# A change to a kernel

A Trainium2 kernel in Tile. Each change is traced through the code before it is run; then its result is given, and at the end why.

## The inputs

From the reference program:

~~~python
D_MODEL = 1024
BATCH = 1
SEQ = 256
DEPTH = 1
CHUNK = 64
N_MEM = 256
N_BRANCH = 4
MIX_W = D_MODEL // 2
CONV_WIDTH = 31
GLA_H = 4
GLA_DK = MIX_W // (2 * GLA_H)
GLA_DV = MIX_W // GLA_H
GLA_LOWRANK = 16
GLA_TAU = 16.0
SB_DH = 64
SB_H = MIX_W // SB_DH
SB_BLOCK = 128
LRU_BLOCKS = 8
LRU_BW = MIX_W // LRU_BLOCKS
LRU_CONV = 4
LRU_C = 8.0
MEM_H = 4
MEM_DH = D_MODEL // MEM_H
N_EXPERTS = 32
TOP_K = 4
MOE_FF = D_MODEL
SWIGLU_LIMIT = 7.0
SWIGLU_ALPHA = 1.702
MOE_BLOCK = 128
LN_EPS = 1e-5
DEEPNORM_ALPHA = (2 * DEPTH) ** 0.25
DEEPNORM_BETA = (8 * DEPTH) ** -0.25
IN_SIZES = (MIX_W, MIX_W,
            GLA_H * GLA_DK, GLA_H * GLA_DK, GLA_H * GLA_DV, GLA_H * GLA_DV, GLA_LOWRANK,
            SB_H * SB_DH, SB_H * SB_DH, SB_H * SB_DH,
            MIX_W, MIX_W,
            N_BRANCH * D_MODEL)
IN_COLS = sum(IN_SIZES)
SPLIT_POINTS = tuple(int(v) for v in np.cumsum(IN_SIZES)[:-1])
kernel_name = "hybrid_streaming_encoder_deepnorm_moe"
~~~

The reference program's inputs, by name, type and shape:

~~~text
x: float32 [1, 256, 1024]
mem: float32 [1, 256, 1024]
ln0_g: float32 [1024]
ln0_b: float32 [1024]
w_in: float32 [1, 1024, 9232]
b_in: float32 [1, 9232]
conv_a_w: float32 [1, 31, 512]
conv_a_b: float32 [1, 512]
ln_a_g: float32 [1, 512]
ln_a_b: float32 [1, 512]
gla_wa2: float32 [1, 16, 256]
gla_ba: float32 [1, 256]
gla_norm_g: float32 [1, 128]
conv_d_w: float32 [1, 4, 512]
conv_d_b: float32 [1, 512]
lru_wa: float32 [1, 8, 64, 64]
lru_ba: float32 [1, 512]
lru_wx: float32 [1, 8, 64, 64]
lru_bx: float32 [1, 512]
lru_lambda: float32 [1, 512]
w_branch: float32 [1, 4, 512, 1024]
w_out: float32 [1, 1024, 1024]
b_out: float32 [1, 1024]
ln1_g: float32 [1, 1024]
ln1_b: float32 [1, 1024]
ca_wq: float32 [1, 1024, 1024]
ca_wk: float32 [1, 1024, 1024]
ca_wv: float32 [1, 1024, 1024]
ca_wo: float32 [1, 1024, 1024]
ln2_g: float32 [1, 1024]
ln2_b: float32 [1, 1024]
router_w: float32 [1, 1024, 32]
router_b: float32 [1, 32]
moe_w1: float32 [1, 32, 1024, 2048]
moe_b1: float32 [1, 32, 2048]
moe_w2: float32 [1, 32, 1024, 1024]
moe_b2: float32 [1, 32, 1024]
ln3_g: float32 [1, 1024]
ln3_b: float32 [1, 1024]
~~~

## The kernel

This version passes the check below. Parts that the changes do not touch are left out, as marked.

~~~python
from contextlib import ExitStack
import concourse.bass as bass
import concourse.tile as tile
from concourse import mybir
from concourse._compat import with_exitstack
F32 = mybir.dt.float32
F32R = mybir.dt.float32r
BF16 = mybir.dt.bfloat16
I32 = mybir.dt.int32
AF = mybir.ActivationFunctionType
ALU = mybir.AluOpType
AX = mybir.AxisListType
ET = mybir.EngineType
PSUM = bass.MemoryType.PSUM
P = 128
D = 1024
T = 256
# ... lines 18 to 28 stand in the diff
GATE_ALPHA = 1.702
LIMIT = 7.0
NEG = -1.0e30
BIG = 1024.0
_COLS = {}
_n = 0
for _name, _w in (("b0", 20), ("b1", 52), ("blr", 1), ("ln0g", 8), ("ln0b", 8), ("caw", 124), ("cab", 4),
                  ("lnag", 4), ("lnab", 4), ("gba", 2), ("gng", 1), ("cdw", 16), ("cdb", 4), ("lba", 4),
                  ("lbx", 4), ("lam", 4), ("ln1g", 8), ("ln1b", 8), ("ln2g", 8), ("ln2b", 8)):
    _COLS[_name] = _n
    _n += _w
NCOL = _n
@with_exitstack
def hybrid_layer_kernel(ctx: ExitStack, tc: tile.TileContext, t, dbg=None):
    nc = tc.nc
    V, A, G, PE, S = nc.vector, nc.scalar, nc.gpsimd, nc.tensor, nc.sync
    ctx.enter_context(tc.manual_schedule())
    def dump(name, ap):
        if dbg and name in dbg:
            S.dma_start(dbg[name], ap)
    xrow = t["x"].rearrange("b (n p) d -> p (b n) d", p=P)
    cp = ctx.enter_context(tc.tile_pool(name="consts", bufs=1))
    slots = {}
    def open_ring(names, **kw):
        pool = ctx.enter_context(tc.tile_pool(name="ring_" + names[0], bufs=1, reuse_waits="tile", **kw))
        slots.update((n, pool) for n in names)
    def slot(where, shape, name, dt=F32):
        return slots[where].tile(shape, dt, tag=where, name=name)
    open_ring(["m", "raw0", "raw1", "hi0", "hi1", "hi2", "lo0", "lo1", "lo2"])
    pre = ctx.enter_context(ExitStack())
    pmm = pre.enter_context(tc.tile_pool(name="pmm", bufs=2, space=PSUM, reuse_waits="tile"))
    pax = pre.enter_context(tc.tile_pool(name="pax", bufs=2, space=PSUM, reuse_waits="tile"))
    pzs = ExitStack()
    pz = pzs.enter_context(tc.tile_pool(name="pz", bufs=4, space=PSUM, side="right", reuse_waits="tile"))
# ... lines 63 to 69 left out
    cols = cp.tile([P, NCOL], F32, name="cols")
    def col(name, j=0, rows=P):
        o = _COLS[name] + j
        return cols[:rows, o:o + 1]
    def bias_col(c):
        return col("b0", c // P) if c < 2560 else col("b1", (c - 2576) // P)
    ident = cp.tile([P, P], F32, name="ident")
    G.memset(ident, 0.0)
    G.affine_select(out=ident, in_=ident, compare_op=ALU.not_equal, fill=1.0, base=0, pattern=[[-1, P]],
                    channel_multiplier=1)
    eps = cp.tile([P, 1], F32, name="eps")
    G.memset(eps, EPS)
    def aggr(pool, st, tag):
        mv = pool.tile([P, 2], F32, tag=tag + "mv", name=tag + "mv", bufs=2)
        V.bn_aggr(mv, st)
        rstd = pool.tile([P, 1], F32, tag=tag + "rs", name=tag + "rs", bufs=2)
        A.activation(rstd, mv[:, 1:2], AF.Sqrt, bias=eps)
        return mv[:, 0:1], rstd
    def norm(x, mean, rstd):
        V.reciprocal(rstd, rstd)
        V.tensor_scalar(x, x, mean, rstd, ALU.subtract, ALU.mult)
# ... lines 91 to 93 left out
    def mm3(out, wa, xa, ks, first=True, last=True):
# ... lines 95 to 101 left out
    class Unit:
# ... lines 103 to 105 left out
        def load(self):
            where = "m" if self.i == 2 else f"raw{(self.i - (self.i > 2)) % 2}"
# ... lines 108 to 125 left out
    chains, conv, heavy = [], [None], []
# ... lines 127 to 146 left out
    def step(n=1):
        for _ in range(n):
            i = st_["done"]
            prime(i + 3, i + 2)
            advance()
            prime(i + 4, i + 3)
            r = queue[i].run(queue[i].w)
            next(r)
            advance()
            for _ in r:
                pass
            st_["done"] += 1
    def cm(ps, j, w, x, k, off=0):
# ... lines 160 to 167 left out
    def psum():
        pool, tag = pms[pmi[0] % len(pms)]
        pmi[0] += 1
        return pool.tile([P, 2, T], F32, tag=tag, name="ps_mm")
    def to_cm(xn, n, dst, g, b, alloc=None):
        for q in range(2):
            ps = alloc() if alloc else pax.tile([P, 4, P], F32, tag="ax", name="ps_tr")
            for j in range(4):
                k = 4 * q + j
                PE.transpose(ps[:, j, :], xn[:, k * P:(k + 1) * P], ident)
            for j in range(4):
                k = 4 * q + j
                o = dst[:, k, n * P:(n + 1) * P]
                if q:
                    V.tensor_scalar(o, ps[:, j, :], col(g, k), col(b, k), ALU.mult, ALU.add)
                else:
                    A.activation(o, ps[:, j, :], AF.Identity, bias=col(b, k), scale=col(g, k))
# ... lines 185 to 205 left out
    def eva_g(q):
        def f(ps):
            sg = ttile(ap, 512, "a_sg").rearrange("p (b t) -> p b t", b=2)
# ... lines 209 to 213 left out
    def ttile(pool, n, tag, bufs=None, dt=F32):
# ... lines 215 to 239 left out
    to_cm(xt[1], 1, hTf, "ln0g", "ln0b", lambda: pz.tile([P, 4, P], F32, tag="z", name="ps_tr"))
# ... lines 241 to 253 left out
    G.affine_select(out=ntri, in_=nones, compare_op=ALU.is_ge, fill=0.0, base=0, pattern=[[-1, P]],
                    channel_multiplier=1)
# ... lines 256 to 259 left out
    for j in (0, 2):
        G.affine_select(out=zmask[:, j, :], in_=zmask[:, j, :], compare_op=ALU.is_gt, fill=NEG, base=0,
                        pattern=[[1, P]], channel_multiplier=-1)
    cmaskf = bp.tile([P, P], F32, name="cmaskf")
    G.memset(cmaskf, 1.0)
    G.affine_select(out=cmaskf, in_=cmaskf, compare_op=ALU.is_ge, fill=0.0, base=0, pattern=[[1, P]],
                    channel_multiplier=-1)
# ... lines 267 to 308 left out
        ps_m = pax.tile([P, T], F32, tag="ax", name="ps_am")
# ... lines 310 to 315 left out
        ps_m = pax.tile([P, T], F32, tag="ax", name="ps_av")
# ... lines 317 to 334 left out
    tcp = xc_.enter_context(tc.tile_pool(name="br_c", bufs=1, reuse_waits="tile"))
# ... lines 336 to 392 left out
                ps = pax.tile([P, T], F32, tag="ax", name="ps_yc")
# ... lines 394 to 402 left out
    tb = xs.enter_context(tc.tile_pool(name="br_b", bufs=1, side="right", reuse_waits="tile"))
    b16, e1, e2, e3 = (ttile(tb, 512, n) for n in ("b16", "e1", "e2", "e3"))
# ... lines 405 to 413 left out
        ps_l = pax.tile([16, T], F32, tag="ax", name="ps_lr")
# ... lines 415 to 419 left out
        ps_x = pax.tile([P, 2, T], F32, tag="ax", name="ps_ga")
# ... lines 421 to 426 left out
        A.activation(e2, e2, AF.Exp, scale=-1.0)
        A.activation(e2, e2, AF.Ln, bias=1.0)
# ... lines 429 to 432 left out
        b3 = b16.rearrange("p (c s) -> p c s", s=64)
        V.tensor_tensor(e3.rearrange("p (c s) -> p c s", s=64), b3[:, :, 63:64].to_broadcast([P, 8, 64]), b3, ALU.subtract)
        A.activation(e1, b16, AF.Exp, scale=1.0 / 16.0)
        A.activation(e2, b16, AF.Exp, scale=-1.0 / 16.0)
        A.activation(e3, e3, AF.Exp, scale=1.0 / 16.0)
# ... lines 438 to 460 left out
    def chain_b():
# ... lines 462 to 466 left out
            ps = pax.tile([P, 4, P], F32, tag="ax", name="ps_st")
# ... lines 468 to 478 left out
        ps = pax.tile([P, 4, P], F32, tag="ax", name="ps_ke")
# ... lines 480 to 488 left out
            ps = pax.tile([P, 2, P], F32, tag="ax", name="ps_kv")
# ... lines 490 to 501 left out
        for n in range(NT):
            for par in range(2):
                hr = slice(par * 64, par * 64 + 64)
                ps = pax.tile([P, 2, P], F32, tag="ax", name="ps_o")
                for j in range(2):
                    h = 2 * j + par
                    PE.matmul(ps[:, j, :], st[:, n, h, :], vb[:, n, h * P:(h + 1) * P], start=True, stop=False,
                              skip_group_check=True)
# ... lines 510 to 545 left out
    td = xs.enter_context(tc.tile_pool(name="br_d", bufs=1, side="right", reuse_waits="tile"))
# ... lines 547 to 563 left out
    def chain_d():
# ... lines 565 to 574 left out
        A.activation(l_e, l_e, AF.Exp, scale=-1.0)
# ... lines 576 to 591 left out
        t2 = xd2.enter_context(tc.tile_pool(name="br_d2", bufs=1, reuse_waits="tile"))
        dr, di, th = (b4(ttile(t2, 4 * T, n)) for n in ("d_r", "d_i", "d_th"))
        ri = (dr, di)
        for m in range(2):
            for q in range(2):
                ps = psum()
                for j in range(2):
                    c = 2 * q + j
                    for par in range(2):
                        rows = slice(par * 64, (par + 1) * 64)
                        PE.matmul(ps[rows, j, :], lru[rows, m, c, :], xc[rows, c, :], start=True, stop=True,
                                  skip_group_check=True)
# ... lines 604 to 619 left out
        A.activation(th, th, AF.Sqrt, scale=-1.0)
# ... lines 621 to 645 left out
            g = ap.tile([P, 2, T], F32, tag="gate", name="gate", bufs=4)
# ... lines 647 to 715 left out
    pm4 = pm4s.enter_context(tc.tile_pool(name="pm4", bufs=4, space=PSUM, side="right", reuse_waits="tile"))
# ... lines 717 to 725 left out
    p3 = small.enter_context(tc.tile_pool(name="p3", bufs=1, side="right", reuse_waits="tile"))
# ... lines 727 to 781 left out
    def unit_v(q):
        def run(w):
# ... lines 784 to 788 left out
            v_done.append(q)
        queue.append(Unit(t["ca_wv"][q], KD, 256, run))
    def half(ps, n, w, ks, first, last):
        sl = slice(n * P, (n + 1) * P)
        mm3(ps, (lambda i: oT[0][:, i, sl], lambda i: oT[1][:, i, sl]),
            (lambda i: w[0][:, i, :], lambda i: w[1][:, i, :]), ks, first, last)
    def eva_o(q, n, ps):
        sl = slice(q * 256, (q + 1) * 256)
        V.scalar_tensor_tensor(h[:, n, sl], h[:, n, sl], ALPHA, ps, ALU.mult, ALU.add)
        V.bn_stats(st2[n][:, q, :], h[:, n, sl])
    def unit_o(q):
        def run(w):
            ps = [psum()[:, 0, :] for _ in range(NT)]
            if q == 0:
                half(ps[0], 0, w, range(6), True, False)
                yield
                half(ps[1], 1, w, range(6), True, False)
                for n in range(NT):
                    half(ps[n], n, w, range(6, 8), False, True)
                    eva_o(q, n, ps[n])
            elif q == 1:
                for n in range(NT):
                    half(ps[n], n, w, range(8), True, True)
                    eva_o(q, n, ps[n])
                    if n == 0:
                        yield
# ... lines 815 to 829 stand in the diff
    unit_k(0)
    for q in range(4):
        unit_out(q)
    for q in range(1, 4):
        unit_k(q)
    for q in range(4):
        unit_q(q)
# ... lines 837 to 840 left out
    chains.append(chain_a())
    chains.append(chain_mem())
    until(NMIX)
    assert not chains, chains
    dump("merged", merged)
    br.close()
    open_ring(["k", "v", "ah", "al", "e1", "e2", "b"])
    rt = ctx.enter_context(tc.tile_pool(name="routing", bufs=1, reuse_waits="tile"))
    merged_x = (slot("ah", [P, KD, T], "merged_hi", F32R), slot("al", [P, KD, T], "merged_lo", F32R))
    for q in range(4):
        sl = slice(2 * q, 2 * q + 2)
# ... lines 852 to 858 stand in the diff
    for kind in GROUPS:
        groups.append([(free_ranks[c].pop(0), c) for c in KINDS[kind]])
    assert not any(free_ranks.values()), free_ranks
# ... lines 862 to 876 stand in the diff
            e = index[r]
        return t[name][bass.ds(e, 1), rows, :].rearrange("o p c -> (o p) c")
    def load_experts(n):
        while loaded[0] < min(n, len(stream)):
            where = ring_order[loaded[0]]
            which, r, k = stream[loaded[0]]
            loaded[0] += 1
            if which == 0:
# ... lines 885 to 897 stand in the diff
    ones32 = p3.tile([P, NE], F32, name="ones32")
    iota = rt.tile([P, T + FB], F32, name="iota")
    aident = rt.tile([P, P], F32, name="aident")
# ... lines 901 to 913 stand in the diff
        G.memset(ones32, 1.0)
        G.iota(iota, pattern=[[1, T + FB]], base=-int(BIG), channel_multiplier=0, allow_small_or_imprecise_dtypes=True)
        G.memset(aident, 0.0)
        G.affine_select(out=aident, in_=aident, compare_op=ALU.not_equal, fill=ALPHA, base=0, pattern=[[-1, P]],
                        channel_multiplier=1)
        G.iota(tie[:, :NE], pattern=[[-1, NE]], base=NE - 1, channel_multiplier=0, allow_small_or_imprecise_dtypes=True)
        G.iota(tie[:, NE:], pattern=[[0, 1]], base=NE - 1, channel_multiplier=-1, allow_small_or_imprecise_dtypes=True)
        G.iota(ecol[:, 0:1], pattern=[[0, 1]], base=0, channel_multiplier=1, allow_small_or_imprecise_dtypes=True)
        for j in range(4):
# ... lines 923 to 937 stand in the diff
                sl = slice(q * D, (q + 1) * D)
                A.copy(b1s[:rows, sl], b1f[:rows, sl])
# ... lines 940 to 945 stand in the diff
    hf = slot("f", [P, KD, T], "h1T_f")
    g1, b1 = bcast("ln1_g"), bcast("ln1_b")
    def chain_ln1():
        mr = [aggr(p3, st1[n], "l1") for n in range(NT)]
        for n in range(NT):
            norm(h[:, n, :], *mr[n])
        yield
        to_cm(h[:, 0, :], 0, hf, "ln1g", "ln1b")
        yield
        to_cm(h[:, 1, :], 1, hf, "ln1g", "ln1b")
# ... lines 956 to 962 left out
    chains.append(chain_ln1())
    step(3)
    qT = slot("m", [P, KD, T], "qT")
    v_done = []
    oT = []
    def chain_att(hd):
        yield
        pr = p3.tile([P, NT, T], F32, tag="pr", name="pr", bufs=4)
        ps = pax.tile([P, NT, T], F32, tag="ax", name="ps_sc")
# ... lines 972 to 974 left out
        mx_ = p3.tile([P, NT], F32, tag="mx", name="mx", bufs=2)
        sm = p3.tile([P, NT], F32, tag="sm", name="sm", bufs=2)
        V.tensor_reduce(mx_, ps, AX.X, ALU.max, negate=True)
        for n in range(NT):
            A.activation(pr[:, n, :], ps[:, n, :], AF.Exp, bias=mx_[:, n:n + 1], accum_out=sm[:, n:n + 1])
        V.reciprocal(sm, sm)
        V.tensor_tensor(pr, pr, sm[:, :, None].to_broadcast([P, NT, T]), ALU.mult)
        while hd not in v_done:
            yield
        pt = p3.tile([P, 2, T], F32, tag="pt", name="pt", bufs=2)
        ps = pax.tile([P, 2, T], F32, tag="ax", name="ps_pt")
        for n in range(NT):
            for m in range(2):
                PE.transpose(ps[:, m, n * P:(n + 1) * P], pr[:, n, m * P:(m + 1) * P], ident)
        V.tensor_copy(pt, ps)
        yield
        if not oT:
            oT.extend([slot("ah", [P, KD, T], "oT_hi", F32R), slot("al", [P, KD, T], "oT_lo", F32R)])
        ps = pax.tile([P, 2, T], F32, tag="ax", name="ps_ov")
        for j in range(2):
            for m in range(2):
                PE.matmul(ps[:, j, :], vm[:, m, (2 * hd + j) * P:(2 * hd + j + 1) * P], pt[:, m, :], start=m == 0, stop=m == 1)
        sl = slice(2 * hd, 2 * hd + 2)
        split(ps, oT[0][:, sl, :], oT[1][:, sl, :])
    step(4)
    load_experts(3)
    step(4)
    load_experts(5)
# ... lines 1003 to 1021 stand in the diff
    kg = rt.tile([P, 2, NT, NE], F32, name="kg")
    kgT = rt.tile([P, 2 * T], F32, name="kgT")[96:]
# ... lines 1024 to 1038 stand in the diff
        V.tensor_scalar(eq, lg, thr, None, ALU.is_equal)
        V.tensor_scalar(nd, m8[:, 0:4], thr, None, ALU.is_equal)
        V.tensor_reduce(sm, nd, AX.X, ALU.add)
        yield
# ... lines 1043 to 1052 stand in the diff
            PE.matmul(ps, onesb, mskb[:, 0, :], start=True, stop=False)
        PE.matmul(ps, tri, mskb[:, n, :], start=n == 0, stop=True)
        V.scalar_tensor_tensor(key[:, n, :], m, -BIG, ps, ALU.mult, ALU.add)
    def gates_of(n, m, ex):
        s2 = r("s2", 1)
# ... lines 1058 to 1075 stand in the diff
            for cap in sorted({c for _, c in group}, reverse=True):
                rs = [r for r, c in group if c == cap]
                w = len(rs) * cap
                V.tensor_tensor(sg[:, n, c0:c0 + w].rearrange("p (e s) -> p e s", s=cap),
                                iota[:, None, :cap].to_broadcast([P, len(rs), cap]),
                                key[:, n, rs[0]:rs[-1] + 1, None].to_broadcast([P, len(rs), cap]), ALU.is_equal)
# ... lines 1082 to 1108 stand in the diff
    for n in range(NT):
# ... lines 1110 to 1124 stand in the diff
    over = p3.tile([1, NE], F32, name="over")
    novr = p3.tile([1, 1], F32, name="novr")
# ... lines 1127 to 1147 stand in the diff
                      skip_group_check=True)
    small.close()
    pre.close()
    open_ring(["n"], side="right")
    mp = ctx.enter_context(tc.tile_pool(name="moe", bufs=1, side="right", reuse_waits="tile"))
    xg = mp.tile([P, KD, P], F32, name="xg")
    ph = ctx.enter_context(tc.tile_pool(name="ph", bufs=1, space=PSUM, reuse_waits="tile"))
    py = ctx.enter_context(tc.tile_pool(name="py", bufs=2, space=PSUM, reuse_waits="tile"))
    def one_bank(shape, name):
        return py.tile(shape, F32, tag="y", name=name)
# ... lines 1158 to 1164 stand in the diff
        if cap == 64:
            return hp_[m][i * 64:i * 64 + 64, :]
        return hp_[0][(2 * m + i) * 32:(2 * m + i) * 32 + 32, :]
    def up(r, cap, x, weight, hp_=None):
        if hp_ is None:
            hp_ = [one_bank([P, 512], "ps_h") for _ in range(2)] if cap == 128 else []
            hp_ += two_banks("ps_h")
        mi = [(m, i) for m in range(2) for i in range(2)]
        for m, i in mi:
            c = (2 * m + i) * 512
            PE.matmul(up_out(cap, hp_, m, i), sel[:96, r:r + 1].to_broadcast([96, cap]), b1s[:, c:c + 512],
                      start=True, stop=False, skip_group_check=True)
        for k in range(KD):
            w = weight(k)
            for m, i in mi:
                c = (2 * m + i) * 512
                PE.matmul(up_out(cap, hp_, m, i), x[:, k, :], w[:, c:c + 512], start=False, stop=k == KD - 1,
                          skip_group_check=True)
        return hp_
    def swiglu(cap, hp_, act):
        for i in range(2 if cap == 128 else 1):
            rows = slice(0, 128 if cap > 32 else 64)
            g, sg = act[rows, i * 512:(i + 1) * 512], mp.tile([P, 512], F32, tag="sg", name="sg")[rows]
            hg, hl = hp_[2 * i][rows, :], hp_[2 * i + 1] if cap > 32 else hp_[0][64:, :]
            V.tensor_scalar(g, hg, LIMIT, None, ALU.min)
            A.activation(sg, g, AF.Sigmoid, scale=GATE_ALPHA)
            if cap > 32:
                lin = hl
            else:
                lin = mp.tile([P, 512], F32, tag="lin", name="lin")[rows]
            V.tensor_scalar(lin, hl, LIMIT, -LIMIT, ALU.min, ALU.max)
            V.scalar_tensor_tensor(g, lin, 1.0, g, ALU.add, ALU.mult)
            V.tensor_tensor(g, g, sg, ALU.mult)
    def transpose_act(cap, act, at):
        rows = 128 if cap > 32 else 64
        for i in range(2 if cap == 128 else 1):
            ps = one_bank([P, 4, rows], "ps_at")
            for j in range(4):
                PE.transpose(ps[:, j, :], act[:rows, i * 512 + j * P:i * 512 + (j + 1) * P], ident[:rows, :rows])
            if cap == 128:
                V.tensor_copy(at[:, 4 * i:4 * i + 4, :], ps)
            else:
                V.tensor_copy(at.rearrange("p (i j) s -> p j i s", i=2), ps.rearrange("p j (i s) -> p j i s", i=2))
        return at
    def at_tile(cap, tag):
        return mp.tile([P, KD * (P if tag == "at" else FB)], F32, tag=tag, name=tag)[:, :KD * cap].rearrange("p (k s) -> p k s", k=KD)
    def scatter(r, cap, off, tag):
        m = 1 if cap == 128 else 2
        sg = mp.tile([P, NT, P], F32, tag="sc", name="sc")[:, :, :m * cap]
        for n in range(NT):
            V.tensor_scalar(sg[:, n].rearrange("p (a s) -> p a s", a=m), iota[:, None, off:off + cap].to_broadcast([P, m, cap]),
                            key[:, n, r:r + 1], gate[:, n, r:r + 1], ALU.is_equal, ALU.mult)
        ps = one_bank([P, NT, P], "ps_sc")[:m * cap]
        for n in range(NT):
            PE.transpose(ps[:, n, :], sg[:, n], ident)
        o = mp.tile([P, NT, P], F32, tag=tag, name=tag)[:m * cap]
        A.copy(o, ps)
        return o
    def down(cap, at, weight, tag="y"):
        ps = [one_bank([P, 512], "ps_y") for _ in range(2 if cap == 128 else 1)]
        for k in range(KD):
            w = weight(k // 2)[:, k % 2, :]
            for q in range(2):
                if cap == 128:
                    o = ps[q]
                elif cap == 64:
                    o = ps[0][q * 64:q * 64 + 64, :]
                else:
                    o = ps[0][(2 * (k % 2) + q) * 32:(2 * (k % 2) + q) * 32 + 32, :]
                PE.matmul(o, at[:, k, :], w[:, q * 512:(q + 1) * 512], start=k < (2 if cap == 32 else 1),
                          stop=k >= KD - (2 if cap == 32 else 1), skip_group_check=True)
        y = mp.tile([P, D if tag == "y" else 512], F32, tag=tag, name=tag)
        if cap == 128:
            A.copy(y[:, :512], ps[0])
            V.tensor_copy(y[:, 512:], ps[1])
        elif cap == 64:
            A.copy(y[:, :512], ps[0])
        else:
            A.copy(y[:64, :512], ps[0][:64, :])
            V.tensor_tensor(y[:64, :512], y[:64, :512], ps[0][64:, :], ALU.add)
        return y
    def combine(cap, y, sc, last=False):
        for n in range(NT):
            for q in range(2):
                if cap == 128:
                    a, b = sc[:, n, :], y[:, q * 512:(q + 1) * 512]
                else:
                    rows = slice(q * cap, q * cap + cap)
                    a, b = sc[rows, n, :], y[rows, :512]
                PE.matmul(acc[n][q], a, b, start=False, stop=last, skip_group_check=True)
    act0 = mp.tile([P, D], F32, name="act0")
    def more_tokens():
        some = [ET.PE, ET.Activation, ET.DVE, ET.SP]
        n_over = nc.values_load(order[0:1, 2 * NE:], engines=some, min_val=0, max_val=NE)
        with tc.If(n_over > 0, preferred_fallthrough_block=False):
            for r in range(NE):
                n_r = nc.values_load(order[0:1, NE + r:NE + r + 1], engines=some, min_val=0, max_val=T)
# ... lines 1262 to 1272 stand in the diff
                        sg = mp.tile([P, NT, P], F32, tag="sc", name="sg1")
                        for n in range(NT):
                            V.tensor_tensor(sg[:, n, :FB], iota[:, off:off + FB], key[:, n, r:r + 1].to_broadcast([P, FB]),
                                            ALU.is_equal)
                        pss = two_banks("ps_g")
                        gather_mm(pss, sg, FB)
                        xo = at_tile(FB, "ao")
                        gather_out(pss, xo, FB)
                        ho = up(r, FB, xo, weight1, [one_bank([P, 512], "ps_ho") for _ in range(2)])
                        act = mp.tile([P, 512], F32, tag="yo", name="yo")
                        swiglu(FB, ho, act)
                        so = scatter(r, FB, off, "to")
                        at = transpose_act(FB, act, at_tile(FB, "ao"))
                        ws = {}
                        def weight2_once(k):
                            if k not in ws:
# ... lines 1289 to 1295 stand in the diff
        c0 = 0
        for r, c in g:
# ... lines 1298 to 1347 stand in the diff
        return slice(q * 512, (q + 1) * 512)
    def stats(n, q):
        V.bn_stats(st[n][:, q, :], acc[n][q])
        if q:
            mr.append(aggr(mp, st[n], "l3"))
    def centre(n, q):
        V.scalar_tensor_tensor(r[:, n, sl(q)], acc[n][q], mr[n][0], g3[:, sl(q)], ALU.subtract, ALU.mult)
    def scale(n, q):
        o = r[:, n, sl(q)]
        if q == 0:
            V.scalar_tensor_tensor(o, o, mr[n][1], b3_[:, sl(q)], ALU.mult, ALU.add)
        else:
            A.mul(o, o, mr[n][1])
            G.tensor_tensor(o, o, b3_[:, sl(q)], ALU.add)
    def store(n, q):
        S.dma_start(orow[:, n, sl(q)], r[:, n, sl(q)])
# ... lines 1364 to 1366 left out
    V.reciprocal(mr[0][1], mr[0][1])
    scale(0, 1)
# ... lines 1369 to 1372 left out
    V.reciprocal(mr[1][1], mr[1][1])
    scale(1, 1)
    centre(0, 0)
    scale(0, 0)
# ... lines 1377 to 1385 left out
def _layout(inputs):
# ... lines 1387 to 1394 left out
    cols = np.concatenate(
# ... lines 1396 to 1431 left out
~~~

## The check

Each version is built for the chip and then run in the instruction-level simulator with its race detector on. The run must end, and the outputs must be finite and agree with the reference within bounds. A version can fail by a data race, a semaphore race, a deadlock, NaN or inf, wrong values, a read of memory that it has not written, or a refusal by the build. The simulator fills memory that was never written with NaN and refuses most reads of bytes that still belong to an earlier tile. Tile gives a tile its slot at its first write; tiles of one tag take their slots in the order in which the code first writes them, while other ready work may be reordered; a deadlock over slots is found when the kernel is built.

## Change 1, to the kernel above

~~~diff
--- before.py
+++ after.py
@@ -18,11 +18,11 @@
 NT = 2
 KD = 8
 NE = 32
-CAPS = [128] * 5 + [64] * 11 + [32] * 16
-GROUPS = "ABBABABABABCBSB"
-KINDS = {"A": (128,), "B": (64, 32, 32), "C": (64, 64), "S": (64,)}
+AHEAD = [0, NE - 1]
+CAPS = [64] * 2 + [128] * 4 + [64] * 10 + [32] * 16
+GROUPS = "CBBABABABABCBB"
+KINDS = {"A": (128,), "B": (64, 32, 32), "C": (64, 64)}
 FB = 64
-MORE_AT = 16
 POOL_PART = 5
 EPS = 1e-5
 ALPHA = 2.0 ** 0.25
@@ -815,15 +815,30 @@
             elif q == 2:
                 w2 = (w, queue[st_["done"] + 1].w)
                 pss = (ps, [psum()[:, 0, :] for _ in range(NT)])
-                for n in range(NT):
-                    for i in range(2):
-                        half(pss[i][n], n, w2[i], range(8), True, True)
-                        eva_o(2 + i, n, pss[i][n])
-                        if n == 1 and i == 0:
-                            ln2_in(0)
-                    if n == 0:
-                        ln2_norm(0)
-                        yield
+                half(pss[0][0], 0, w2[0], range(8), True, True)
+                eva_o(2, 0, pss[0][0])
+                h_in(0, 0, 4)
+                half(pss[1][0], 0, w2[1], range(8), True, True)
+                eva_o(3, 0, pss[1][0])
+                ln2_stats(0)
+                yield
+                h_in(1, 0, 4)
+                half(pss[0][1], 1, w2[0], range(8), True, True)
+                eva_o(2, 1, pss[0][1])
+                h_in(0, 4, 8)
+                half(pss[1][1], 1, w2[1], range(4), True, False)
+                logits(0, 0, 8)
+                logits(1, 0, 4)
+                h_in(1, 4, 6)
+                half(pss[1][1], 1, w2[1], range(4, 8), False, True)
+                ln2_norm(0)
+                choice[0] = choose(0)
+                next(choice[0])
+                eva_o(3, 1, pss[1][1])
+                ln2_stats(1)
+                h_in(1, 6, 8, True)
+                logits(1, 4, 6)
+                logits(1, 6, 8)
             else:
                 yield
         queue.append(Unit(t["ca_wo"][q], KD, 256, run))
@@ -852,7 +867,8 @@
         split(merged[:, sl, :], merged_x[0][:, sl, :], merged_x[1][:, sl, :])
     kT = slot("k", [P, KD, T], "kT")
     vm = slot("v", [P, NT, D], "vm")
-    ring = ["e1", "e2", "f", "x0", "x1", "k", "m", "raw0", "raw1", "hi1", "lo1", "hi2", "lo2", "hi0", "lo0", "ah", "al", "b", "n"]
+    ring = ["e1", "e2", "f", "x0", "x1", "k", "m", "raw0", "raw1", "hi1", "lo1", "hi2", "lo2", "hi0", "lo0", "ah", "al", "v", "b",
+            "n"]
     ring_order = ring * (12 * NE // len(ring) + 2)
     free_ranks = {c: [r for r in range(NE) if CAPS[r] == c] for c in set(CAPS)}
     groups = []
@@ -862,15 +878,14 @@
     units = [u for g in groups for u in g]
     stream = []
     for i, (r, _) in enumerate(units + [(None, 0)]):
-        if r is not None:
-            stream += [(0, r, k) for k in range(KD)]
-        if i != 1:
-            stream += [(1, units[max(i - 1, 0)][0], k) for k in range(KD // 2)]
-    w1, w2, index = [[] for _ in range(NE)], [[] for _ in range(NE)], {0: 0}
+        first = [(0, r, k) for k in range(KD)] if r is not None else []
+        second = [(1, units[i - 1][0], k) for k in range(KD // 2)] if i else []
+        stream += second + [(2, None, 0)] + first if i == NE - 1 else first + second
+    w1, w2, index, gb3 = [[] for _ in range(NE)], [[] for _ in range(NE)], {}, []
     loaded = [0]
     def expert_rows(name, r, rows, e=None):
-        if r == 0:
-            return t[name][0, rows, :]
+        if r < len(AHEAD):
+            return t[name][AHEAD[r], rows, :]
         if e is None:
             if r not in index:
                 index[r] = nc.values_load(order[0:1, r:r + 1], engines=[ET.SP], min_val=0, max_val=NE - 1)
@@ -885,13 +900,20 @@
                 w = slot(where, [P, 2 * D], "w1")
                 S.dma_start(w, expert_rows("moe_w1", r, slice(k * P, (k + 1) * P)))
                 w1[r].append(w)
+            elif which == 2:
+                w = slot(where, [P, 2, D], "gb3")
+                for j in range(2):
+                    S.dma_start(w[:, j, :], t["ln3_" + "gb"[j]].rearrange("(o d) -> o d", o=1).to_broadcast([P, D]))
+                gb3.append(w)
             else:
                 w = slot(where, [P, 2, D], "w2")
                 S.dma_start(w, expert_rows("moe_w2", r, slice(k * 256, (k + 1) * 256)).rearrange("(j p) c -> p j c", p=P))
                 w2[r].append(w)
-    misc = slot("b", [P, 2 * D], "misc")
-    rw = misc[:, 0:KD * NE].rearrange("p (k e) -> p k e", k=KD)
-    rb = misc[:, KD * NE:(KD + 1) * NE]
+    rwf, rwg = (p3.tile([P, KD, NE], F32, name=n) for n in ("rw", "rwg"))
+    rb = p3.tile([P, NE], F32, name="rb")
+    rsum = p3.tile([NE, 2], F32, name="rsum")
+    rgb = p3.tile([P, 2, NE], F32, name="rgb")
+    gb2 = slot("b", [P, 2, D], "gb2")
     b1f = slot("e1", [96, 2 * D], "b1f")
     tri = p3.tile([P, P], BF16, name="tri")
     onesb = p3.tile([P, P], BF16, name="onesb")
@@ -901,13 +923,17 @@
     b12 = rt.tile([P, 2 * D], BF16, name="b12")
     b1s, b2 = b12[:96], b12[96:].bitcast(F32)
     sel = rt.tile([P, NE], BF16, name="sel")
-    self_ = p3.tile([P, NE], F32, name="selF")
+    self_ = rt.tile([P, NE], F32, name="selF")
     tie = p3.tile([P, NE + 1], F32, name="tie")
     ecol = p3.tile([P, 2], BF16, name="ecol")
     caps = p3.tile([1, NE], F32, name="caps")
     def chain_const():
-        S.dma_start(rw, t["router_w"])
+        S.dma_start(rwf, t["router_w"])
         S.dma_start(rb, t["router_b"].rearrange("(o d) -> o d", o=1).to_broadcast([P, NE]))
+        for j in range(2):
+            S.dma_start(gb2[:, j, :], t["ln2_" + "gb"[j]].rearrange("(o d) -> o d", o=1).to_broadcast([P, D]))
+        o = _COLS["ln2g"]
+        G.tensor_tensor(rwg, rwf, cols[:, o:o + KD, None].to_broadcast([P, KD, NE]), ALU.mult)
         G.memset(tri, 1.0)
         G.affine_select(out=tri, in_=tri, compare_op=ALU.is_gt, fill=0.0, base=0, pattern=[[1, P]], channel_multiplier=-1)
         G.memset(onesb, 1.0)
@@ -923,15 +949,25 @@
             rows = slice(32 * j, 32 * j + 32)
             if j:
                 G.tensor_scalar(tie[rows, NE:], tie[rows, NE:], float(32 * j), None, ALU.add)
-            G.memset(tie[32 * j:32 * j + 1, NE:], BIG * BIG)
-        G.memset(tie[:, 0:1], BIG * BIG)
+            for i, e in enumerate(AHEAD):
+                G.affine_select(out=tie[rows, NE:], in_=tie[rows, NE:], compare_op=ALU.not_equal, fill=BIG * BIG / (i + 1),
+                                base=-e, pattern=[[0, 1]], channel_multiplier=1)
+        for i, e in enumerate(AHEAD):
+            G.memset(tie[:, e:e + 1], BIG * BIG / (i + 1))
         for c in sorted(set(CAPS)):
             ranks = [r for r in range(NE) if CAPS[r] == c]
-            G.memset(caps[:, ranks[0]:ranks[-1] + 1], float(c))
+            for r in ranks:
+                if r - 1 not in ranks:
+                    n = next(n for n in range(1, NE + 1) if r + n not in ranks)
+                    G.memset(caps[:, r:r + n], float(c))
         for j in range(3):
             S.dma_start(b1f[32 * j:32 * j + 32, :], t["moe_b1"])
         yield
         yield
+        ps = pax.tile([NE, 2], F32, tag="ax", name="ps_rs")
+        for k in range(KD):
+            PE.matmul(ps, rwf[:, k, :], cols[:, o + k:o + k + KD + 1:KD], start=k == 0, stop=k == KD - 1)
+        V.tensor_copy(rsum, ps)
         for rows in (96, 64, 32):
             for q in range(2):
                 yield
@@ -940,6 +976,11 @@
                 if rows > 32:
                     V.tensor_tensor(b1f[:rows - 32, sl], b1f[:rows - 32, sl], b1s[:rows - 32, sl], ALU.subtract)
         S.dma_start(b2, t["moe_b2"])
+        ps = pax.tile([P, 2, NE], F32, tag="ax", name="ps_rgb")
+        for j in range(2):
+            PE.matmul(ps[:, j, :], rsum[:, j:j + 1].to_broadcast([NE, P]), ident[:NE, :NE], start=True, stop=True)
+        V.tensor_scalar(rgb[:, 0, :], ps[:, 0, :], -1.0, None, ALU.mult)
+        V.tensor_tensor(rgb[:, 1, :], ps[:, 1, :], rb, ALU.add)
     chains.append(chain_const())
     step(5)
     h1x = (slot("ah", [P, KD, T], "h1T_hi", F32R), slot("al", [P, KD, T], "h1T_lo", F32R))
@@ -1003,19 +1044,31 @@
     st2 = [p3.tile([P, 4, 6], F32, tag="st", bufs=4, name=f"st2{n}") for n in range(NT)]
     scr = p3.tile([P, 1], F32, name="scr")
     h2T = [None]
+    mr2, choice, ps_lg = {}, {}, {}
+    def ln2_stats(n):
+        mv = p3.tile([P, 2], F32, tag="l2mv", name="l2mv", bufs=2)
+        V.bn_aggr(mv, st2[n])
+        rstd = p3.tile([P, 1], F32, tag="l2rs", name="l2rs", bufs=2)
+        A.activation(rstd, mv[:, 1:2], AF.Sqrt, bias=eps)
+        mr2[n] = (mv[:, 0:1], rstd)
     def ln2_norm(n):
-        norm(h[:, n, :], *aggr(p3, st2[n], "l2"))
-    def ln2_in(n):
-        to_cm(h[:, n, :], n, h2T[0], "ln2g", "ln2b", lambda: psum()[:, :, :].rearrange("p a (b c) -> p (a b) c", c=P))
-    step(2)
-    assert not chains, chains
-    h2T[0] = slot("v", [P, KD, T], "h2T")
-    A.activation(scr, eps, AF.Sqrt)
-    load_experts(12)
-    step(2)
-    ln2_norm(1)
-    gate = p3.tile([P, NT, NE], F32, name="gate")
-    key = p3.tile([P, NT, NE], F32, name="key")
+        mean, rstd = mr2[n]
+        nmr = p3.tile([P, 1], F32, tag="l2nm", name="l2nm", bufs=2)
+        V.reciprocal(rstd, rstd)
+        V.tensor_scalar(nmr, mean, rstd, -1.0, ALU.mult, ALU.mult)
+        A.activation(h[:, n, :], h[:, n, :], AF.Identity, bias=nmr, scale=rstd)
+    def h_in(n, k0, k1, on_v=False):
+        ps = psum().rearrange("p a (b c) -> p (a b) c", c=P)
+        for k in range(k0, k1):
+            PE.transpose(ps[:, k - k0, :], h[:, n, k * P:(k + 1) * P], ident)
+        (V.tensor_copy if on_v else A.copy)(h2T[0][:, k0:k1, n * P:(n + 1) * P], ps[:, :k1 - k0, :])
+    def logits(n, k0, k1):
+        if k0 == 0:
+            ps_lg[n] = pax.tile([P, NE], F32, tag="ax", name="ps_lg")
+        for k in range(k0, k1):
+            PE.matmul(ps_lg[n], h2T[0][:, k, n * P:(n + 1) * P], rwg[:, k, :], start=k == 0, stop=k == KD - 1)
+    gate = rt.tile([P, NT, NE], F32, name="gate")
+    key = rt.tile([P, NT, NE], F32, name="key")
     mskb4 = p3.tile([P, NT, 4 * NE], BF16, name="mskb")
     mskb = mskb4[:, :, :NE]
     order = rt.tile([1, 2 * NE + 1], I32, name="order")
@@ -1024,15 +1077,12 @@
     gT = kgT[:, T:]
     def r(nm, w=NE):
         return p3.tile([P, w], F32, tag="r_" + nm, name="r_" + nm, bufs=2)
-    def logits(n):
-        ps = pax.tile([P, NE], F32, tag="ax", name="ps_lg")
-        for k in range(KD):
-            PE.matmul(ps, h2T[0][:, k, n * P:(n + 1) * P], rw[:, k, :], start=k == 0, stop=k == KD - 1)
-        return ps
-    def choose(n, ps):
+    def choose(n):
         lg, m8, eq, ceq, nd, ex, sm, m, ng = (r("lg"), r("m8", 8), r("eq"), r("ceq"), r("nd", 4), r("ex"),
                                               r("sum", 1), r("mask"), r("ng", 1))
-        V.tensor_tensor(lg, ps, rb, ALU.add)
+        mean, rstd = mr2[n]
+        V.scalar_tensor_tensor(lg, rgb[:, 0, :], mean, ps_lg[n], ALU.mult, ALU.add)
+        V.scalar_tensor_tensor(lg, lg, rstd, rgb[:, 1, :], ALU.mult, ALU.add)
         dump(f"lg_{n}", lg)
         V.max(m8, lg)
         thr = m8[:, 3:4]
@@ -1043,10 +1093,12 @@
         V.tensor_tensor_scan(ceq, ones32, eq, 0.0, ALU.mult, ALU.add)
         V.tensor_scalar(ng, m8[:, 0:1], -1.0, None, ALU.mult)
         V.scalar_tensor_tensor(eq, ceq, sm, eq, ALU.is_le, ALU.mult)
-        A.activation(ex, lg, AF.Exp, bias=ng)
         V.scalar_tensor_tensor(m, lg, thr, eq, ALU.is_gt, ALU.add)
         V.tensor_copy(mskb4[:, n, :].rearrange("p (j e) -> p j e", j=4), m[:, None, :].to_broadcast([P, 4, NE]))
-        yield m, ex
+        yield m, (ex, lg, ng)
+    def exps(ex, lg, ng):
+        A.activation(ex, lg, AF.Exp, bias=ng)
+        return ex
     def place(n, m):
         ps = pax.tile([P, NE], F32, tag="ax", name="ps_pos")
         if n:
@@ -1058,18 +1110,27 @@
         V.scalar_tensor_tensor(ex, ex, 1.0, m, ALU.mult, ALU.mult, accum_out=s2)
         V.reciprocal(s2, s2)
         V.tensor_scalar(gate[:, n, :], ex, s2, None, ALU.mult)
+    step(2)
+    assert not chains, chains
+    h2T[0] = slot("v", [P, KD, T], "h2T")
+    A.activation(scr, eps, AF.Sqrt)
+    load_experts(12)
+    step(2)
+    ln2_norm(1)
+    m0, ex0 = next(choice[0])
     A.activation(scr, eps, AF.Exp)
-    c0 = choose(0, logits(0))
-    next(c0)
-    ln2_in(1)
-    m0, ex0 = next(c0)
+    c1 = choose(1)
+    next(c1)
+    place(0, m0)
+    m1, ex1 = next(c1)
+    place(1, m1)
+    ex0, ex1 = exps(*ex0), exps(*ex1)
     pm4s.close()
     pacc = ctx.enter_context(tc.tile_pool(name="pacc", bufs=1, space=PSUM, side="right", reuse_waits="tile"))
     acc = [[pacc.tile([P, 512], F32, name=f"acc{n}{q}") for q in range(2)] for n in range(NT)]
     def residual(n):
-        for k in range(KD):
-            PE.matmul(acc[n][k // 4][:, k % 4 * P:(k % 4 + 1) * P], h2T[0][:, k, n * P:(n + 1) * P], aident,
-                      start=k % 4 == 0, stop=False, skip_group_check=True)
+        for q in range(2):
+            PE.matmul(acc[n][q], aident, h[:, n, q * 512:(q + 1) * 512], start=True, stop=False, skip_group_check=True)
     def onehot(sg, key, group):
         for n in range(NT):
             c0 = 0
@@ -1082,27 +1143,18 @@
                 c0 += w
             yield
         yield
-    def gather_mm(pss, sg, w):
-        for k in range(KD):
+    def gather_mm(pss, sg, w, ks=range(KD)):
+        for k in ks:
             for n in range(NT):
                 PE.matmul(pss[k // 4][:, k % 4 * w:(k % 4 + 1) * w], h[:, n, k * P:(k + 1) * P], sg[:, n, :w],
                           start=n == 0 and k % 4 == 0, stop=n == NT - 1, skip_group_check=True)
     def gather_out(pss, xg, w):
-        for k in range(KD):
-            o, ps = xg[:, k, :w], pss[k // 4][:, k % 4 * w:(k % 4 + 1) * w]
-            if k < 4:
-                A.activation(o, ps, AF.Identity, bias=col("ln2b", k), scale=col("ln2g", k))
-            else:
-                V.tensor_scalar(o, ps, col("ln2g", k), col("ln2b", k), ALU.mult, ALU.add)
+        for i in range(2):
+            (V.tensor_copy if i else A.copy)(xg[:, 4 * i:4 * i + 4, :w], pss[i][:, :4 * w].rearrange("p (k s) -> p k s", k=4))
     sg0 = rt.tile([P, NT, P], F32, tag="sg2", name="sg2")
-    one0 = onehot(sg0, key, groups[0])
-    lg1 = logits(1)
-    place(0, m0)
-    residual(0)
-    c1 = choose(1, lg1)
-    next(c1)
-    next(one0)
-    m1, ex1 = next(c1)
+    for n in range(NT):
+        V.tensor_tensor(sg0[:, n, :].rearrange("p (e s) -> p e s", s=FB), iota[:, None, :FB].to_broadcast([P, 2, FB]),
+                        key[:, n, AHEAD[0]:AHEAD[1] + 1:AHEAD[1] - AHEAD[0], None].to_broadcast([P, 2, FB]), ALU.is_equal)
     krow = p3.tile([P, NE + 1], F32, name="krow")
     rank = p3.tile([P, 1], F32, name="rank")
     ps = pax.tile([P, NE + 1], F32, tag="ax", name="ps_cnt")
@@ -1110,15 +1162,15 @@
         PE.matmul(ps[:, :NE], onesb, mskb[:, n, :], start=n == 0, stop=n == NT - 1)
     for n in range(NT):
         PE.matmul(ps[:, NE:], mskb4[:, n, :], onesb[:, 0:1], start=n == 0, stop=n == NT - 1)
-    place(1, m1)
     V.scalar_tensor_tensor(krow, ps, float(NE), tie, ALU.mult, ALU.add)
     V.tensor_copy(ecol[:, 1:2], ps[:, NE:])
     V.scalar_tensor_tensor(self_, krow[:, :NE], krow[:, NE:], ones32, ALU.is_gt, ALU.mult, accum_out=rank)
     V.tensor_scalar(sel, iota[:, :NE], BIG, rank, ALU.add, ALU.is_equal)
+    gather_mm(acc[1], sg0, P, range(4))
     ps = pax.tile([P, 2 * NE], F32, tag="ax", name="ps_ord")
     for i in range(2):
         PE.matmul(ps[0:1, i * NE:(i + 1) * NE], ecol[0:32, i:i + 1], sel[0:32, :], start=True, stop=True)
-    next(one0)
+    gather_mm(acc[1], sg0, P, range(4, KD))
     V.tensor_copy(order[:, :2 * NE], ps[0:1, :])
     load_experts(len(ring) - 1)
     dump("order", order)
@@ -1127,21 +1179,9 @@
     V.scalar_tensor_tensor(over, ps[0:1, NE:], 1.0, caps, ALU.mult, ALU.is_gt, accum_out=novr)
     V.tensor_copy(order[:, 2 * NE:], novr)
     V.tensor_copy(self_, sel)
-    gather_mm(acc[1], sg0, P)
     gates_of(0, m0, ex0)
     gates_of(1, m1, ex1)
     A.activation(scr, eps, AF.Sigmoid)
-    ps = pax.tile([P, 2 * T], F32, tag="ax", name="ps_kgT")[96:]
-    for i, a in enumerate((key, gate)):
-        for n in range(NT):
-            PE.matmul(ps[:, i * T + n * P:i * T + (n + 1) * P], a[:, n, :], ident, start=True, stop=True)
-    V.tensor_copy(kgT, ps)
-    ps = pax.tile([P, 2, NT, NE], F32, tag="ax", name="ps_kg")
-    for i in range(2):
-        for n in range(NT):
-            PE.matmul(ps[:, i, n, :], kgT[:, i * T + n * P:i * T + (n + 1) * P], self_[96:, :], start=True, stop=True)
-    V.tensor_copy(kg, ps)
-    key, gate = kg[:, 0], kg[:, 1]
     def bias2(n):
         for q in range(2):
             PE.matmul(acc[n][q], gT[:, n * P:(n + 1) * P], b2[:, q * 512:(q + 1) * 512], start=False, stop=False,
@@ -1158,7 +1198,28 @@
     def two_banks(name):
         ps = ph.tile([P, 2, 512], F32, tag="h", name=name)
         return [ps[:, i, :] for i in range(2)]
-    gather_out(acc[1], xg, P)
+    for k in range(KD):
+        o, ps = xg[:, k, :], acc[1][k // 4][:, k % 4 * P:(k % 4 + 1) * P]
+        if k < 4:
+            A.activation(o, ps, AF.Identity, bias=col("ln2b", k), scale=col("ln2g", k))
+        else:
+            V.tensor_scalar(o, ps, col("ln2g", k), col("ln2b", k), ALU.mult, ALU.add)
+    for j in range(2):
+        for n in range(NT):
+            G.tensor_tensor(h[:, n, :], h[:, n, :], gb2[:, j, :], ALU.add if j else ALU.mult)
+    def by_rank_t():
+        ps = one_bank([P, 2 * T], "ps_kgT")[96:]
+        for i, a in enumerate((key, gate)):
+            for n in range(NT):
+                PE.matmul(ps[:, i * T + n * P:i * T + (n + 1) * P], a[:, n, :], ident, start=True, stop=True)
+        V.tensor_copy(kgT, ps)
+    def by_rank():
+        ps = one_bank([P, 2, NT, NE], "ps_kg")
+        for i in range(2):
+            for n in range(NT):
+                PE.matmul(ps[:, i, n, :], kgT[:, i * T + n * P:i * T + (n + 1) * P], self_[96:, :], start=True, stop=True)
+        V.tensor_copy(kg, ps)
+        return kg[:, 0], kg[:, 1]
     def up_out(cap, hp_, m, i):
         if cap == 128:
             return hp_[2 * i + m]
@@ -1262,11 +1323,11 @@
                 with tc.If(n_r > CAPS[r], preferred_fallthrough_block=False):
                     e = nc.values_load(order[0:1, r:r + 1], engines=[ET.Activation], min_val=0, max_val=NE - 1) if r else None
                     def weight1(k):
-                        w = slot("v", [P, 2 * D], "w1")
+                        w = slot(spare, [P, 2 * D], "w1")
                         A.dma_start(w, expert_rows("moe_w1", r, slice(k * P, (k + 1) * P), e))
                         return w
                     def weight2(k):
-                        w = slot("v", [P, 2, D], "w2")
+                        w = slot(spare, [P, 2, D], "w2")
                         A.dma_start(w, expert_rows("moe_w2", r, slice(k * 256, (k + 1) * 256), e).rearrange("(j p) c -> p j c", p=P))
                         return w
                     for off in range(CAPS[r], T, FB):
@@ -1289,7 +1350,6 @@
                                 ws[k] = weight2(k)
                             return ws[k]
                         combine(FB, down(FB, at, weight2_once, "yo"), so)
-    at = y = None
     eps3 = mp.tile([P, 1], F32, name="eps3")
     firsts, place_in = {}, {}
     for gi, g in enumerate(groups):
@@ -1298,50 +1358,52 @@
             place_in[r] = slice(c0, c0 + c)
             c0 += c
         firsts[g[-1][0]] = gi + 1
-    for i in range(NE + 1):
-        r, cap = units[i] if i < NE else (None, 0)
+    bias2_left = [1, 0]
+    spare, result = ring_order[len(stream):len(stream) + 2]
+    for i in range(NE):
+        r, cap = units[i]
         pr, pcap = units[i - 1] if i else (None, 0)
-        load_experts(min(12 * i + 36, 12 * MORE_AT + 8 + len(ring)) if i <= MORE_AT else 12 * i + 36)
-        nxt = groups[firsts[r]] if r is not None and firsts.get(r, len(groups)) < len(groups) else None
+        last = i == NE - 1
+        load_experts(12 * i + 36)
+        nxt = groups[firsts[r]] if firsts.get(r, len(groups)) < len(groups) else None
         if nxt:
             sg2 = rt.tile([P, NT, P], F32, tag="sg2", name="sg2")
             list(onehot(sg2, key, nxt))
-        if i and cap == 128:
+        if i and (cap == 128 or last):
             sc = scatter(pr, pcap, 0, "ta")
-        if i < NE:
-            hp_ = up(r, cap, xg[:, :, place_in[r]], w1[r].__getitem__)
-        if i and cap != 128:
+        if last:
+            combine(pcap, down(pcap, at, w2[pr].__getitem__), sc)
+            more_tokens()
+        hp_ = up(r, cap, xg[:, :, place_in[r]], w1[r].__getitem__)
+        if i and cap != 128 and not last:
             sc = scatter(pr, pcap, 0, "ta")
-        if i < NE:
-            swiglu(cap, hp_, act0)
-        if i > 1:
+        if i == 0:
+            by_rank_t()
+        if last:
+            sc = scatter(r, cap, 0, "ta")
+        swiglu(cap, hp_, act0)
+        if last:
+            A.activation(eps3, eps, AF.Sqrt)
+        if i and not last:
             y = down(pcap, at, w2[pr].__getitem__)
-        if i == NE:
-            A.activation(eps3, eps, AF.Sqrt)
         if i == 0:
+            residual(0)
+            key, gate = by_rank()
             residual(1)
         if nxt:
             pss = two_banks("ps_g")
             w = sum(c for _, c in nxt)
             gather_mm(pss, sg2, w)
             gather_out(pss, xg, w)
-        if i < NE:
-            at = transpose_act(cap, act0, at_tile(cap, "at"))
-        if i == 0:
-            y = down(cap, at, w2[r].__getitem__)
-        else:
-            combine(pcap, y, sc, i == NE)
-        if i in range(NE - 8, NE - 8 + NT):
-            bias2(i - NE + 8)
-        if i == MORE_AT:
-            more_tokens()
-    free = iter(ring_order[len(stream):])
-    g3 = slot(next(free), [P, D], "g3")
-    b3_ = slot(next(free), [P, D], "b3")
-    S.dma_start(g3, t["ln3_g"].rearrange("(o d) -> o d", o=1).to_broadcast([P, D]))
-    S.dma_start(b3_, t["ln3_b"].rearrange("(o d) -> o d", o=1).to_broadcast([P, D]))
+        at = transpose_act(cap, act0, at_tile(cap, "at"))
+        if i and not last:
+            combine(pcap, y, sc)
+        if pcap == 128 and bias2_left:
+            bias2(bias2_left.pop())
+    combine(cap, down(cap, at, w2[r].__getitem__), sc, True)
+    g3, b3_ = gb3[0][:, 0, :], gb3[0][:, 1, :]
     orow = t["out"].rearrange("b (n p) d -> p (b n) d", p=P)
-    r = slot(next(free), [P, NT, D], "r")
+    r = slot(result, [P, NT, D], "r")
     st = [mp.tile([P, 2, 6], F32, name=f"l3st{n}") for n in range(NT)]
     mr = []
     def sl(q):
~~~

### Trace

1. Hunks in order.
- Constants: AHEAD=[0,31]; CAPS has ranks 0-1 at 64, 2-5 at 128, 6-15 at 64, 16-31 at 32; new GROUPS.
- unit_o q==2: h_in, logits, ln2_stats and choose interleaved; psum() tiles and pax "ax".
- ring gains "v", 20 slots.
- stream gains a gb3 item (which==2); expert_rows is static for r<2.
- rw, rwg, rb, rsum, rgb in p3; gb2 takes slot "b"; self_ moves to rt.
- chain_const: rwg, tie, caps, ps_rs, ps_rgb.
- Logits now come from un-normalised h; gate and key move to rt; Exp deferred.
- residual reads h; gather_out is a plain copy; sg0 built from key columns 0 and 31.
- by_rank moves into the MoE loop; h takes gb2 on GpSimd; more_tokens runs at the last trip in slot `spare`.

2. Groups. "CBBABABABABCBB" has 4 A, 8 B, 2 C. Rank 128: 4. Rank 64: 8+4=12, CAPS has 2+10=12. Rank 32: 16. The assert holds. Group 0 is ranks (0,1) at 64 each, matching sg0 with FB=64. The slice `0:32:31` gives columns 0 and 31. The second C follows seven 64-ranks already taken (0,1, then 6-11 for six B groups), so it gets 12,13, contiguous as `rs[0]:rs[-1]+1` needs. The last unit is rank 31, cap 32.

3. tie. The column iota holds 31-p. For j>0 the rows get +32j, so every quadrant holds 31-e. affine_select uses `base=-e`, `channel_multiplier=1` on `tie[rows, NE:]`. Is the channel index counted from the slice start or absolute? The Trainium skill does not say. If relative, each quadrant gets BIG² at e=0 and BIG²/2 at e=31. If absolute, only quadrant 0 is filled: quadrant 1 sees p=32..63, never 0 or 31. In that case sel[32:96] and self_[96:] would rank expert 0 by its count, and b1 and by_rank would be wrong. The engine view addresses channels from an operand's start partition, which favours the relative reading; the risk stays open. krow values: 32·count+BIG² ≤ 2^20+8192, exact in fp32. Row and column values agree, so expert 0 has rank 0 and expert 31 rank 1, since ordinary keys stay under 8224.

4. caps memsets. c=64: r=0 gives n=2; r=6 gives n=10. c=128: r=2, n=4. c=32: r=16, n=16. All 32 columns are written.

5. Logit algebra. logit = rstd·(h·rwg − mean·Σg·rw) + Σb·rw + rb. ps_rs: `cols[:, o+k:o+k+9:8]` picks ln2g[k] and ln2b[k], which are adjacent in _COLS. rsum[:,0]=Σg·rw, rsum[:,1]=Σb·rw. ps_rgb: lhsT is rsum[:,j] broadcast [32,128], rhs identity, so out[p,e]=rsum[e,j]. Both j use start=True in one bank with single matmuls; only bits clear, data remains. choose computes (−Σg·rw·mean + ps)·rstd + rgb1, with rstd already inverted by ln2_norm. choose(0) follows ln2_norm(0), choose(1) follows ln2_norm(1). One PSUM tensor input each. Correct.

6. h_in reads. h_in(0,0,4) reads columns 0-511, finished by q=0,1. h_in(0,4,8) comes after eva_o(3,0) and before ln2_norm(0). h_in(1,0,4) reads 0-511; h_in(1,4,6) follows eva_o(2,1); h_in(1,6,8) follows eva_o(3,1) and precedes ln2_norm(1). Every logits call follows its h_in. All reads see un-normalised h.

7. psum slots. The tiles of q==2 in first-write order: pss00, h_in, pss10, h_in, pss01, h_in, pss11, h_in(1,4,6), h_in(1,6,8). Each is released by its evacuation before two later ones, except pss11, which is live across h_in(1,4,6). That needs two live tiles of a tag; pmm has bufs=2 and pm4 bufs=4. The make-up of `pms` is left out. pax: ps_lg0 and ps_lg1 are both live. ps_lg0 is released in choose(0)'s first part. place(0) takes its slot; place(1) comes after next(c1) has read ps_lg1. ps_cnt, then ps_ord: two slots suffice. `r_` tags have bufs=2 for two choose calls; lg and ng live until exps, with no third tile.

8. The deferred `next(choice[0])` returns `m, (ex, lg, ng)`; exps unpacks three names. gate and key are defined before step(2), and the closure names exist when unit 2 runs.

9. gather into acc[1]. range(4) writes bank 0, range(4,8) bank 1, start on k%4==0, n==0. ps_ord lies in another bank. h is normalised without gamma here, and the xg loop applies ln2g/ln2b. Then GpSimd applies gb2 to h, in SBUF, after the gather reads. Later gathers, more_tokens and residual read the full h2, so the plain gather_out is right. Empty slots become zero instead of b, and scatter drops them. residual gives acc = ALPHA·h with start=True over the whole bank; residual(1) waits on the xg reads.

10. Acc order. i=0: residual(0), residual(1), no combine. i=1: combine(pr=0). bias2 runs at the first two trips with pcap==128, after gT exists. The last combine has stop=True. key is rank-ordered after i=0; nxt is first built at i=1 (firsts[1]=1), after by_rank. key and gate in rt survive small.close(); self_ too.

11. Ring. Stream length 32·12+1=385. load_experts(19) fills indices 0-18: index 17 is "v", waiting on h2T's last reader, the logits matmuls; index 18 is "b", held by gb2, whose GpSimd readers are written later, after open_ring(["n"]). Does that deadlock? The w2 DMA on SP waits for gb2's release. The GpSimd ops depend on gb2's DMA, issued earlier, on the gather and on ln2_norm, none behind that SP DMA. No cycle, provided the builder accepts a new tile of tag "b" before the old one's readers are traced; the loop already relies on that with 12·i+36 items requested against 20 slots, so later-written readers are part of the scheme.

12. Stream order. Items 0-7 w1(0), 8-15 w1(1), 16-19 w2(0), 20-27 w1(unit 2), and so on, matching PE order up(i), down(i-1). SP values_load of order follows item 19. At the end: 368-371 w2(30), 372 gb3, 373-380 w1(31), 381-384 w2(31). spare is index 385, 385 mod 20=5, "k"; its previous holder is item 365 (w1 of unit 30, items 356-363 being w1(30)? count: unit i≥1 starts at 8+12(i-1), so unit 30 starts at 356, w2(29) is 364-367). Item 365 is w2(29), released at trip 30, before more_tokens. result is "m", item 366, also free. gb3 sits in slot 12, reused by no item up to 384 or 386. Items 381-384 wait on 361-364, all consumed before more_tokens.

13. more_tokens with rank 1: e is loaded but unused; expert 31 is static, in line with step 3. `at` is rewritten after down(pcap) at the last trip; sc of r is made after combine.

14. Space: rw, rwg, rb, rgb add about 2.4 KiB to p3, gate and key shift to rt; the total cannot be formed from printed lines.

15. No certain fault was found. The riskiest new access is the sliced affine_select on tie, correct if channels count from the slice start; next is item 18 taking "b", closed by gb2's GpSimd readers depending on nothing behind it. The forecast is a pass.

Verdict before the run: it passes the check (chance of passing: 62 in 100).

### Result

The version passed the check. It also gave the right result on a Trainium2 chip.

## Why change 1 passed

A near version failed with a data race:

~~~text
PsumBankConflict: PSUM bank conflict (core 0): PE WRITE(acc00_5013) and the earlier PE WRITE(acc00_5013) both use PSUM bank 4, partitions 0-31, and nothing orders them: the earlier instruction is PE instruction #5223 and engine PE is only synchronized with PE instructions through #5218. PSUM collision: two Tensor Engine matmuls from different row tiles (stationary operands at SBUF partitions 0 and 96, tiling mode 32x128) write the same PSUM bank quadrant (partitions 0-127 and 0-127) without ordering. The PE array runs different row tiles of one tiling mode concurrently; on trn2 this is NRT error 1004 (PSUM_COLLISION) at 4 or more fp32 columns per matmul and silently wrong sums at 1-2 columns [cut]
~~~

From that version to this one:

~~~diff
--- before.py
+++ after.py
@@ -1359,4 +1359,5 @@
             c0 += c
         firsts[g[-1][0]] = gi + 1
+    bias2_left = [1, 0]
     spare, result = ring_order[len(stream):len(stream) + 2]
     for i in range(NE):
@@ -1398,6 +1399,6 @@
         if i and not last:
             combine(pcap, y, sc)
-        if i in range(NE - 8, NE - 8 + NT):
-            bias2(i - NE + 8)
+        if pcap == 128 and bias2_left:
+            bias2(bias2_left.pop())
     combine(cap, down(cap, at, w2[r].__getitem__), sc, True)
     g3, b3_ = gb3[0][:, 0, :], gb3[0][:, 1, :]
~~~

The danger is the neighbour of `bias2` on TensorE. Its stationary operand `gT` comes from `kgT`, sliced `[96:]`: 32 rows from partition 96, writing `acc[n][q]`. A `combine` with cap 32 writes `acc[n][0]` from `sc[rows, n, :]` at partitions 0-31, another row tile of the same mode.

The rule stands in the message and in the Trainium skill, page PSUM — Partial Sum Buffer, which agree: TensorE writes from different row tiles of one tiling mode into one bank quadrant collide unless synchronised.

The near version called `bias2(0)` at i=24. Under the new GROUPS, unit 23 ends a B group with cap 32, so `combine(pcap, y, sc)` wrote `acc[0][0]` from partition 0 just before. That fits acc00, partitions 0 and 96, mode 32x128: in the printed code only `bias2` writes `acc[0][0]` with a stationary operand at partition 96, and this cap-32 combine is the write beside it from partition 0.

The original kernel had the same `range(NE - 8, NE - 8 + NT)`. There units 23 and 24 formed the C group, so the preceding combines used 64 rows, a different tiling mode.

`if pcap == 128 and bias2_left:` keeps this version right. The A units are 8, 12, 16 and 20, so `bias2(0)` runs at i=9 and `bias2(1)` at i=13, each after a 128-row combine. The next combines, at i=10 and i=14, use 64 rows. The chip run was also right.

The trace in hindsight. The pass was reached without the deciding cause. Step 10 noted that `bias2` runs at the first two trips with pcap==128, but checked only that `gT` exists, not the row tiles of neighbouring writes to `acc`. Step 15 ranked other risks first.

Step 2 is false in "seven 64-ranks already taken": ranks 0, 1 and 6-11 make eight; ranks 12 and 13 for the second C group stand.

Step 3 guessed that `affine_select` counts channels from the slice start; the right results support that. Step 7 rested on the left-out `pms`. Step 11 rested on existing practice for slot "b", and step 14 formed no total; the build accepted both.

To carry over. When a change reorders units of different row counts or moves a matmul that accumulates into a shared PSUM bank, list the neighbouring TensorE writes to that bank on the actual trips, with the start partition and row count of each stationary operand. Different row tiles of one tiling mode must not write one bank quadrant unsynchronised.
